# A change to a kernel

A Trainium2 kernel in raw Bass. Each change is traced through the code before it is run; then its result is given, and at the end why.

## The inputs

From the reference program:

~~~python
D_MODEL = 2048
BATCH = 1
SEQ = 256
DEPTH = 1
DEC_BATCH = 8
DEC_SEQ = 4
PAST_LEN = 256
PAGE_SIZE = 128
HEAD_DIM = 128
N_HEADS_TOTAL = D_MODEL // HEAD_DIM
N_HEADS_B = N_HEADS_TOTAL // 2
N_GROUPS_A = N_HEADS_TOTAL - N_HEADS_B
W_B = N_HEADS_B * HEAD_DIM
W_A = N_GROUPS_A * HEAD_DIM
D_MIX = W_A + W_B
CHUNK = 128
MOBA_BLOCK = 256
MOBA_TOPK = 3
MOBA_GATHER_ROWS = 64
NUM_BUCKETS = 32
MAX_DISTANCE = 1024
CONV_W = 3
D_FF = ((8 * D_MODEL // 3 + 127) // 128) * 128
ALPHA = (2 * DEPTH) ** 0.25
BETA = (8 * DEPTH) ** -0.25
LN_EPS = 1e-5
NEG_INF = -1e30
kernel_name = 'hymba_gmlp_moba_convffn_decoder_step'
_drawn_inputs = setup_inputs
def setup_inputs(seed: int = 0) -> dict:
    key = jax.random.key(seed)
    ks = jax.random.split(key, 32)
    f32 = jnp.float32
    n_pages = PAST_LEN // PAGE_SIZE
    n_used = DEC_BATCH * n_pages
    n_phys = n_used + max(1, n_used // 4)
    def nrm(k, shape, s):
        return jax.random.normal(k, shape, f32) * s
    page_table = jax.random.permutation(ks[0], n_phys)[:n_used].reshape(DEC_BATCH, n_pages).astype(jnp.int32)
    return {
        'x_prompt': nrm(ks[1], (BATCH, SEQ, D_MODEL), 1.0),
        'x_sample': nrm(ks[2], (DEC_BATCH, DEC_SEQ, D_MODEL), 1.0),
        'cache_k': nrm(ks[3], (DEPTH, n_phys, PAGE_SIZE, N_HEADS_B, HEAD_DIM), 1.0),
        'cache_v': nrm(ks[4], (DEPTH, n_phys, PAGE_SIZE, N_HEADS_B, HEAD_DIM), 1.0),
        'state_ffn_conv': nrm(ks[5], (DEPTH, DEC_BATCH, CONV_W - 1, 2 * D_FF), 1.0),
        'page_table': page_table,
        'c_prompt': nrm(ks[6], (BATCH, D_MODEL), 1.0),
        'c_sample': nrm(ks[7], (DEC_BATCH, D_MODEL), 1.0),
        'w_ada': nrm(ks[8], (DEPTH, D_MODEL, 6 * D_MODEL), 0.5 * D_MODEL ** -0.5),
        'b_ada': nrm(ks[9], (DEPTH, 6 * D_MODEL), 0.02),
        'w_in': nrm(ks[10], (DEPTH, D_MODEL, 3 * W_B + 2 * W_A), D_MODEL ** -0.5),
        'ln_sgu_g': 1.0 + nrm(ks[11], (DEPTH, W_A), 0.1),
        'ln_sgu_b': nrm(ks[12], (DEPTH, W_A), 0.02),
        'w_s': nrm(ks[13], (DEPTH, N_GROUPS_A, CHUNK, CHUNK), CHUNK ** -0.5),
        'b_s': 1.0 + nrm(ks[14], (DEPTH, N_GROUPS_A, CHUNK), 0.1),
        'rel_bias': nrm(ks[15], (NUM_BUCKETS, N_HEADS_B), 0.5),
        'norm_a_g': 1.0 + nrm(ks[16], (DEPTH, W_A), 0.1),
        'norm_b_g': 1.0 + nrm(ks[17], (DEPTH, W_B), 0.1),
        'w_out': nrm(ks[18], (DEPTH, D_MIX, D_MODEL), BETA * D_MIX ** -0.5),
        'ln1_g': 1.0 + nrm(ks[19], (DEPTH, D_MODEL), 0.1),
        'ln1_b': nrm(ks[20], (DEPTH, D_MODEL), 0.02),
        'w_up': nrm(ks[21], (DEPTH, D_MODEL, 2 * D_FF), D_MODEL ** -0.5),
        'w_conv': nrm(ks[22], (DEPTH, CONV_W, 2 * D_FF), CONV_W ** -0.5),
        'b_conv': nrm(ks[23], (DEPTH, 2 * D_FF), 0.02),
        'w_down': nrm(ks[24], (DEPTH, D_FF, D_MODEL), BETA * D_FF ** -0.5),
        'ln2_g': 1.0 + nrm(ks[25], (DEPTH, D_MODEL), 0.1),
        'ln2_b': nrm(ks[26], (DEPTH, D_MODEL), 0.02),
    }
def setup_inputs(seed=0):
    import zlib
    import numpy as np
    out = dict(_drawn_inputs(seed))
    spreads = {}
    factors = {'ln_sgu_b': 2.905,
     'b_s': 6.115,
     'norm_a_g': 5.522,
     'norm_b_g': 5.584,
     'ln1_b': 2.878,
     'b_conv': 8.0,
     'ln2_b': 2.907}
    for name, (base, spread) in spreads.items():
        noise = np.random.default_rng([zlib.crc32(name.encode()), seed]).standard_normal(out[name].shape)
        drawn = base * np.exp(spread * noise) if base else spread * noise
        out[name] = __import__('jax').numpy.asarray(drawn.astype(out[name].dtype))
    for name, factor in factors.items():
        out[name] = (out[name] * factor).astype(out[name].dtype)
    return out
~~~

## The kernel

This version passes the check below. Parts that the changes do not touch are left out, as marked.

~~~python
import math
from contextlib import ExitStack
import concourse.bass as bass
import numpy as np
from concourse import mybir
F32 = mybir.dt.float32
F32R = mybir.dt.float32r
I32 = mybir.dt.int32
ALU = mybir.AluOpType
ACT = mybir.ActivationFunctionType
AX = mybir.AxisListType
P = 128
D = 2048
SEQ = 256
NSEQ, TOK = 8, 4
SAMP = NSEQ * TOK
ROWS = SEQ + SAMP
HEADS = 8
PAST = 256
PAGES = 2
FF = 5504
KT = D // P
FT = FF // P
BUCKETS, MAXDIST = 32, 1024
ALPHA = 2.0 ** 0.25
EPS = 1e-5
NEG = -1e30
SCALE = float(P) ** -0.5
UW = SEQ + 2 + NSEQ * (TOK + 2)
CW = UW - 2
TABLES = 1 + 4 * TOK
OUT_BANKS = (2, 3)
MODS = 9
SLAB = 2 * 4 * P
RING = 4
AHEAD = 3
IN_GROUPS = 10
CHUNKS = [(0, 2), (2, 2), (4, 4), (8, 4), (12, 4)]
LAST = len(CHUNKS) - 1
LAST_ORDER = [8, 9, 6, 7, 4, 5, 0, 1, 2, 3]
def group_of(c, p):
    return LAST_ORDER[p] if c == LAST else p
IN_SLABS = [(c, g, half) for c, (_, nk) in enumerate(CHUNKS) for g in range(IN_GROUPS) for half in range(nk // 2)]
IN_N = len(IN_SLABS)
UP_GROUPS = [8, 8, 5]
S_IN = 0
S_OUT = S_IN + IN_N
S_UP = [S_OUT + 32, S_OUT + 128, S_OUT + 224]
S_DN = [S_UP[0] + 64, S_UP[1] + 64, S_UP[2] + 48]
def slab_columns(s):
    tail = S_UP[2] + 40 <= s < S_DN[2] or (s >= S_DN[2] and (s - S_DN[2]) % 6 == 5)
    return SLAB // 2 if tail else SLAB
TD_OUT = 3 * IN_GROUPS * len(CHUNKS)
TD_OUT_B = TD_OUT + 8
TD_UP = [TD_OUT_B + 3 * n for n in (4, 16, 28)]
TD_DN = [TD_OUT_B + 3 * 12, TD_OUT_B + 3 * 24, TD_OUT_B + 3 * 33 + 1]
GROUPS_BEFORE = [0, 8, 16]
ADA_STEPS = 16
A_UP = 160
A_LATE = 116
G1, SH2, SC2, G2 = 32, 48, 64, 80
HALF = 8
ADA_RING, BURST = 8, 4
MOD_UNITS = [(0, HALF, 0, 16), (8, HALF, 2, 18), (16, 16, 4, 20), (32, 16, 8, 24), (48, 16, G1, G1 + 4), (64, 16, 12, 28),
             (80, 16, G1 + 8, G1 + 12), (96, 16, SH2, SH2 + 4), (112, 16, SC2, SC2 + 4), (128, 16, SH2 + 8, SH2 + 12),
             (144, 16, SC2 + 8, SC2 + 12)]
GATE_UNITS = (4, 6)
# ... lines 68 to 74 stand in the diff
def ada_turn_of(a):
# ... lines 76 to 82 stand in the diff
V_SB = V_SG + HEADS
V_ALL = V_SB + HEADS
C_ID, C_TRI, C_M32, C_MP, C_MN, C_BD = 0, 128, 256, 512, 544, 576
C_ALL = 608
REL_MAX = PAST + TOK - 1
REL_N = REL_MAX + 1 + 127
def buckets(n):
    nf = np.maximum(n, 1).astype(np.float32)
    half = BUCKETS // 2
    large = half + (np.log(nf / np.float32(half)) / np.float32(math.log(MAXDIST / half)) * np.float32(half)).astype(np.int32)
    return np.where(n < half, n, np.minimum(large, BUCKETS - 1))
def shape_constants():
    c = np.zeros((P, C_ALL), np.float32)
    i = np.arange(P)
    c[:, C_ID:C_ID + P] = np.eye(P)
    c[:, C_TRI:C_TRI + P] = i[None, :] >= i[:, None]
    own = (np.arange(SAMP)[None, :] // TOK == np.arange(NSEQ)[:, None]).astype(np.float32)
    c[:, C_M32:C_M32 + NSEQ * SAMP] = own.reshape(1, -1)
    mine = (i[:, None] % SAMP) // TOK == np.arange(SAMP)[None, :] // TOK
    c[:, C_MP:C_MP + SAMP] = mine
    c[:, C_MN:C_MN + SAMP] = np.where(mine, 0.0, NEG)
    j = np.arange(SAMP)
    c[:SAMP, C_BD:C_BD + SAMP] = j[None, :] % TOK >= j[:, None] % TOK
    rel = REL_MAX - np.arange(REL_N)
    hot = np.zeros((BUCKETS + 1, REL_N), np.float32)
    hot[np.where(rel >= 0, buckets(np.maximum(rel, 0)), BUCKETS), np.arange(REL_N)] = 1.0
    return c, hot
SBUF_BYTES = 212800
class Steps:
    def __init__(self, eng, sem):
        self.eng, self.sem, self.n, self.it, self.per, self.start = eng, sem, 0, None, 0, 0
    def link(self, ins):
        self.n += 1
        ins.then_inc(self.sem, 1)
        self.eng.wait_ge(self.sem, self.n if self.it is None else self.it * self.per + self.n)
    def enter(self, it, per):
        self.it, self.per, self.start = it, per, self.n
    def leave(self, iterations):
        assert self.n - self.start == self.per, (self.n - self.start, self.per)
        self.n += self.per * (iterations - 1)
        self.it = None
def decoder_layer_program(nc, io, n_phys):
    with ExitStack() as ctx:
        base = (nc.sbuf_base + 31) // 32 * 32
        ctx.enter_context(nc.sbuf_tensor("arena", [P, SBUF_BYTES // 4], F32))
        top = 0
        def place(name, shape, dt=F32, over=None):
            nonlocal top
            size = (4 * int(np.prod(shape[1:])) + 31) // 32 * 32
            offset = top if over is None else over
            if over is None:
                top += size
            assert offset + size <= SBUF_BYTES - 32, (name, offset + size)
            return nc.alloc_sbuf_tensor_at(name, shape, dt, offset=base + offset), offset
        T = KT * ROWS
        xT, _ = place("xT", [P, T])
        hH, o_h = place("hH", [P, T], F32R)
        hL, o_hl = place("hL", [P, T], F32R)
        modT, _ = place("modT", [P, 96 * MODS])
        vec, _ = place("vec", [P, V_ALL])
        cst, _ = place("cst", [P, C_ALL])
        ones, _ = place("ones", [P, P])
        cT, _ = place("cT", [P, KT * 32])
        raw, _ = place("raw", [P, RING * SLAB])
        wH, _ = place("wH", [P, RING * SLAB], F32R)
        wL, _ = place("wL", [P, RING * SLAB], F32R)
        ada, _ = place("ada", [P, RING * 1024])
        adaS, _ = place("adaS", [P, 512])
# ... lines 151 to 153 left out
        small, _ = place("small", [P, 160])
        cw, _ = place("cw", [P, 16])
        pages, _ = place("pages", [1, 16], I32)
        S4, o_s4 = place("S4", [P, 4 * ROWS])
        RN, _ = place("RN", [P, 2 * ROWS], over=o_s4)
# ... lines 159 to 164 left out
        mix, _ = place("mix", [P, 32 * ROWS], F32R, over=o_proj)
        adaX, _ = place("adaX", [P, 2 * 1024], over=o_h + 4 * H_SLOTS * ROWS)
        adaY, _ = place("adaY", [P, 2 * 1024], over=o_hl + 4 * H_SLOTS * ROWS)
        H32, _ = place("H32", [P, 4 * ROWS], over=o_v)
        hot, _ = place("hot", [BUCKETS + 1, REL_N], over=o_vn)
        rbias, _ = place("rbias", [BUCKETS + 1, HEADS], over=o_vn + 1568)
        bvec, _ = place("bvec", [HEADS, 2 * REL_N], over=o_vn + 1632)
        RR, _ = place("RR", [P, 2 * ROWS], over=o_vas)
        VA0, _ = place("VA0", [P, 1024], over=o_h)
        VA1, _ = place("VA1", [P, 1024], over=o_hl)
        Lp, _ = place("Lp", [P, 2 * 384], over=o_va)
        Pp, _ = place("Pp", [P, 2 * 384], over=o_va + 3072)
        PTp, _ = place("PTp", [P, 2 * 384], over=o_va + 6144)
        BS, _ = place("BS", [P, 1024], over=o_vn)
        SG, _ = place("SG", [SAMP, 1024], over=o_s4)
        SH, _ = place("SH", [SAMP, 1024], over=o_past)
        SBi, _ = place("SBi", [P, 2 * ROWS], over=o_h)
        E4, _ = place("E4", [P, 2 * TOK], over=o_h + 2304)
        Qm, _ = place("Qm", [P, 2 * 256], over=o_h + 2336)
        Ls, _ = place("Ls", [P, 2 * ROWS], over=o_h + 4608)
        PTs, _ = place("PTs", [P, 4 * P], over=o_h + 6912)
        TB, _ = place("TB", [P, HEADS * 256], over=o_h + 9216)
        PN, _ = place("PN", [SAMP, 2 * P], over=o_h + 17408)
        KV0, _ = place("KV0", [P, 2048], over=o_hl + 9216)
        KV1, _ = place("KV1", [P, 2048], over=o_hl)
        PTm, _ = place("PTm", [P, 2 * 512], over=o_ws)
        OS, _ = place("OS", [P, 2 * P], over=o_bd)
        top = region
        ffH, _ = place("ffH", [P, 16 * ROWS], F32R)
        ffL, _ = place("ffL", [P, 16 * ROWS], F32R)
        U, _ = place("U", [P, 4 * UW])
        CV, o_cv = place("CV", [P, 4 * CW])
        SA, o_sa = place("SA", [P, 2 * CW])
        Ff, _ = place("Ff", [P, 2 * ROWS])
        E, _ = place("E", [P, 2 * FT * 18])
        DG, _ = place("DG", [P, 6 * P], over=o_cv)
        H2, _ = place("H2", [P, 4 * ROWS], over=o_sa)
# ... lines 202 to 208 left out
        ada_in = [sem(f"ada_in{i}") for i in range(ADA_RING)]
# ... lines 210 to 298 left out
        def _(pe):
# ... lines 300 to 316 left out
            def ada_slab(slot, turn, k, copies, bank=6):
                if k == 0:
                    pe.wait_ge(adaS_ready, copies)
                pe.wait_ge(ada_in[slot], turn * 16 + 16)
# ... lines 321 to 325 left out
            def ada_half_slab(slot, turn, j, copies, bank):
                if j == 0 and copies:
                    pe.wait_ge(adaS_ready, copies)
                pe.wait_ge(ada_in[slot], turn * 16 + 16)
# ... lines 330 to 336 left out
            def ada_next(a):
                q = max(u for u in range(len(MOD_UNITS)) if MOD_UNITS[u][0] <= a)
                first, n, _, _ = MOD_UNITS[q]
                step = ada_half_slab if n == HALF else ada_slab
                if a == MOD_UNITS[2][0]:
                    released(pe, "bias")
                if a == MOD_UNITS[U_SC2][0]:
                    released(pe, "s PN")
                step(a % ADA_RING, ada_turn_of(a), a - first, max(q - 1, 0) if q < U_SC2 else q, ada_bank(q))
            def bursts_after(i):
                for a in range(ada_through(i - 1), ada_through(i)):
                    ada_next(a)
                if i in TURN_AT:
                    q = TURN_AT[i]
                    ada_turn(q, ("turn", q), blocks=1 if MOD_UNITS[q][1] == HALF else 2)
            def ada_turn(copies, job, it=0, per=0, blocks=2, bank=7):
                pe.wait_ge(adaS_ready, copies + 1)
                b = take(pe, job, bank, it, per)
                for j in range(blocks):
                    mm = nc.tensor.transpose(b[:, j * P:(j + 1) * P], adaS[:, j * P:(j + 1) * P], ident)
                fill(mm, job)
# ... lines 358 to 396 left out
            for a in range(HALF):
                ada_next(a)
            pe.wait_ge(small_in, 16 * 2)
            ada_turn(0, ("turn", 0), blocks=1)
            for i, (c, g, half) in enumerate(IN_SLABS):
# ... lines 402 to 486 left out
            def out_slab(n):
                g, j = divmod(n, 2)
                pe.wait_ge(m_split, 4 * j + 4)
                products(S_OUT + n, n, lambda kk: mix_hi(4 * j + kk), lambda kk: mix_lo(4 * j + kk), OUT_BANKS, j == 0, j == 1, ktiles=4,
                         taking=lambda t: take(pe, ("out a", g, t), OUT_BANKS[t]))
                bursts_after(S_OUT + n)
# ... lines 493 to 520 left out
                for kt in range(2):
                    mm = nc.tensor.transpose(b[:, (2 * hh + kt) * P:(2 * hh + kt + 1) * P], Ls[:, hh * ROWS + kt * P:hh * ROWS + (kt + 1) * P], ident)
            fill(mm, "s PT")
            b = take(pe, "s PN", 6)
            for hh in range(2):
                mm = nc.tensor.transpose(b[0:SAMP, hh * P:(hh + 1) * P], Ls[:, hh * ROWS + PAST:(hh + 1) * ROWS], ident)
            fill(mm, "s PN")
            attend(HEADS - 1)
            out_slab(8)
            take(pe, "O 0", 0)
            take(pe, "O 1", 1)
            past_values(0)
            sum_squares("sum b", 7, 2, 8, 0, SEQ)
            past_values(1)
            out_slab(9)
            past_values(2)
            out_slab(10)
            past_values(3)
            out_slab(11)
            past_values(4)
            past_values(5)
            out_slab(12)
            past_values(6)
            past_values(7)
            released(pe, "s PN")
            for h in range(HEADS):
                hh, hq = divmod(h, 4)
                mm = nc.tensor.matmul(ps[32 * hq:32 * hq + 32, hh, 0:P], PN[0:SAMP, hh * P + 32 * hq:hh * P + 32 * hq + 32],
                                      Vn[0:SAMP, h * P:(h + 1) * P], start=False, stop=True)
                if h == 3:
                    fill(mm, "O 0")
            fill(mm, "O 1")
            out_slab(13)
            released(pe, "O 0")
            released(pe, "O 1")
            b = take(pe, "OT", 5)
            nc.tensor.transpose(b[:, 0:P], OS[:, 0:P], ident)
            fill(nc.tensor.transpose(b[:, P:2 * P], OS[:, P:2 * P], ident), "OT")
            out_slab(14)
            sum_squares("sum s", 4, 3, 8, SEQ, ROWS)
            out_slab(15)
            def turn_rows(g, ln):
                pe.wait_ge(s4_ready, 4 * ln + g + 1)
                for r, bank in enumerate((4, 5, 7)):
                    n = P if r < 2 else SAMP
                    b = take(pe, ("rows", ln, g, r), bank)
                    for t in range(4):
                        mm = nc.tensor.transpose(b[0:n, t * P:(t + 1) * P], tile(S4, t, r * P, r * P + n), ident)
                    fill(mm, ("rows", ln, g, r))
            def spread_rows(ln):
                pe.wait_ge(diag_ready, ln + 1)
                for j in range(2):
                    b = take(pe, ("ln", ln, j), 4 + j)
                    for r in range(3):
                        n = P if r < 2 else SAMP
                        mm = nc.tensor.matmul(b[:, r * P:r * P + n], ones[0:n, :], DG[0:n, (2 * r + j) * P:(2 * r + j) * P + n],
                                              start=True, stop=True)
                    fill(mm, ("ln", ln, j))
            for g in range(4):
                for j in range(4):
                    if g == 0 and j == 0:
                        pe.wait_ge(m_split, 17)
                    products(S_OUT + 16 + 4 * g + j, j, lambda kk: mix_hi(8 + 2 * j + kk), lambda kk: mix_lo(8 + 2 * j + kk),
                             range(4), j == 0, j == 3, taking=lambda t: take(pe, ("out", g, t), t))
# ... lines 585 to 600 stand in the diff
                    pe.wait_ge(h2_ready, j // 2 + 1)
                    products(s + j, i0 + j, lambda kk: tile(hH, 2 * j + kk), lambda kk: tile(hL, 2 * j + kk),
                             banks, j == 0, j == 7, taking=lambda t: take(pe, (job, banks[t]), banks[t], it, per))
                    if units is not None and j % BURST == BURST - 1:
                        for k in range(i0 + j - BURST + 1, i0 + j + 1):
                            ada_slab(k % RING, units * 4 + ada_turn_of(A_UP + k), k, units + Q_UP)
            def after_loop(banks, per, iterations):
                for bank in banks:
                    taken[bank] += per * (iterations - 1)
            for ph in range(3):
                if ph == 0:
                    with pe.Fori(0, 2) as u:
                        up_group(u * 16 + S_UP[0], 0, ("up", 0, "a"), u, 2, units=u)
                        up_group(u * 16 + S_UP[0] + 8, 8, ("up", 0, "b"), u, 2, units=u)
                        ada_turn(u + Q_UP, ("turn up",), u, 1)
                    after_loop(range(4), 2, 2)
                    after_loop([7], 1, 2)
                    done[7] += 1
                    with pe.Fori(0, 4) as g:
                        up_group(g * 8 + S_UP[0] + 32, 0, ("up", 0, "c"), g, 1)
                    after_loop(range(4), 1, 4)
                else:
                    with pe.Fori(0, UP_GROUPS[ph]) as g:
                        up_group(g * 8 + S_UP[ph], 0, ("up", ph), g, 1)
                    after_loop(range(4), 1, UP_GROUPS[ph])
                if ph == 2:
                    up_group(S_UP[2] + 40, 0, ("up tail",), 0, 0, halves=1)
                if ph < 2:
                    with pe.Fori(0, 4) as g:
                        for j in range(8):
                            pe.wait_ge(ff_ready, GROUPS_BEFORE[ph] + j + 1)
                            products(g * 8 + S_DN[ph] + j, j, lambda kk: tile(ffH, 2 * j + kk), lambda kk: tile(ffL, 2 * j + kk),
                                     range(4), j == 0, j == 7, taking=lambda t: take(pe, ("down", ph, t), t, g, 1))
                    after_loop(range(4), 1, 4)
                else:
                    for g in range(4):
                        for j in range(6):
                            if g == 0:
                                pe.wait_ge(ff_ready, GROUPS_BEFORE[2] + j + 1)
                            products(S_DN[2] + 6 * g + j, 6 * g + j, lambda kk: tile(ffH, 2 * j + kk),
                                     lambda kk: tile(ffL, 2 * j + kk), range(4), j == 0, j == 5, ktiles=2 if j < 5 else 1,
                                     taking=lambda t: take(pe, ("down", 2, g, t), t))
                            if g and j == 2:
                                turn_rows(g - 1, 1)
                    turn_rows(3, 1)
                    spread_rows(1)
        @block.sync
        def _(sp):
            def load(s, source, index, slot, cols=SLAB):
                if not isinstance(s, int) or s >= RING:
                    sp.wait_ge(split_done, s - RING + 1)
                src = source[bass.ds(index, 1), :, :].rearrange("a p c -> (a p) c") if not isinstance(index, int) else source[index, :, :]
                sp.dma_start(raw[:, slot * SLAB:slot * SLAB + cols], src).then_inc(raw_in[slot], 16)
            def load_ada(a, slot):
                if not isinstance(a, int) or a >= A_UP:
                    sp.wait_ge(ada_used, a - RING + 1)
                elif a >= ADA_RING:
                    sp.wait_ge(ada_used, a - ADA_RING + 1)
                src = io["w_ada"][bass.ds(a, 1), :, :].rearrange("a p c -> (a p) c") if not isinstance(a, int) else io["w_ada"][a, :, :]
                sp.dma_start(ada_slot(slot), src).then_inc(ada_in[slot], 16)
            for a in range(HALF):
                load_ada(a, a)
            for s in range(RING):
                load(s, io["w_in"], s, s)
            issued = HALF
            for i in range(-1, S_UP[0]):
                limit = ada_through(i - 2) + (BURST if i < 2 else ADA_RING)
                if i < S_OUT + 15:
                    limit = min(limit, A_LATE)
                if issued <= A_LATE < limit:
                    sp.wait_ge(kv_used, 2 * NSEQ)
                for a in range(issued, limit):
                    load_ada(a, a % ADA_RING)
                issued = max(issued, limit)
                s = i + 5
                if s < S_OUT:
                    load(s, io["w_in"], s, s % RING)
                elif s < S_UP[0]:
                    load(s, io["w_out"], s - S_OUT, s % RING)
                elif s < S_UP[0] + AHEAD:
                    load(s, io["w_up"], s - S_UP[0], s % RING)
            for a in range(issued, A_UP):
                load_ada(a, a % ADA_RING)
            with sp.Fori(0, 2) as u:
                for i in range(16):
                    load(u * 16 + (S_UP[0] + i + AHEAD), io["w_up"], u * 16 + (i + AHEAD), (i + AHEAD) % RING)
                    load_ada(u * 16 + (A_UP + i), i % RING)
            def stream(s0, source, index0, n):
                with sp.Fori(0, n // 4) as m:
                    for j in range(4):
                        load(m * 4 + (s0 + j), source, m * 4 + (index0 + j), (s0 + j) % RING)
                for j in range(n // 4 * 4, n):
                    load(s0 + j, source, index0 + j, (s0 + j) % RING)
            stream(S_UP[0] + 35, io["w_up"], 35, 29)
            stream(S_DN[0], io["w_down"], 0, 32)
            stream(S_UP[1], io["w_up"], 64, 64)
            stream(S_DN[1], io["w_down"], 32, 32)
            stream(S_UP[2], io["w_up"], 128, 40)
            for j in range(8):
                load(S_UP[2] + 40 + j, io["w_up_tail"], j, j % RING, SLAB // 2)
            for g in range(4):
                for j in range(6):
                    s = S_DN[2] + 6 * g + j
                    if j < 5:
                        load(s, io["w_down"], 64 + 5 * g + j, s % RING)
                    else:
                        load(s, io["w_down_tail"], g, s % RING, SLAB // 2)
        @block.scalar
        def _(act):
            def eps_col(i):
                return small[:, 140 + i:141 + i]
            def hi(s, n4, slot, cols=SLAB):
                act.wait_ge(raw_in[slot], n4 * 16 + 16)
                if not isinstance(s, int) or s >= RING:
                    act.wait_ge(used, s - RING + 1)
                o = slot * SLAB
                nc.scalar.activation(wH[:, o:o + cols], raw[:, o:o + cols], ACT.Copy).then_inc(hi_done, 1)
            def hi_ahead(s0, n0, i):
                j = i + AHEAD
                hi(s0 + j, n0 + j // RING, j % RING)
            def ada_copy(upto, bank=6, turn=None, cols=256):
                act.wait_ge(ada_used, upto)
                if turn is not None:
                    filled(act, turn)
                nc.scalar.activation(adaS[:, 0:cols], ps[:, bank, 0:cols], ACT.Copy).then_inc(adaS_ready, 1)
            def unit_copy(q):
                a, n, _, _ = MOD_UNITS[q]
                ada_copy(a + n, ada_bank(q), ("turn", q - 1) if q else None, cols=P if n == HALF else 256)
            def h_hi(p):
                act.wait_ge(h32_ready, p + 1)
                nc.scalar.activation(tiles(hH, 2 * p % H_SLOTS, 2), tiles(H32, p % 2 * 2, 2), ACT.Copy).then_inc(hH_ready, 1)
            def gelu(k, p):
                in_done(act, p)
                v = proj[:, k * ROWS:(k + 4) * ROWS]
# ... lines 735 to 790 left out
            def out_step(n):
                hi_ahead(S_OUT, S_OUT // 4, n)
# ... lines 793 to 854 left out
                b = filled(act, "OT")
                rows = b[:, 0:256].rearrange("p (h c) -> p h c", h=8)
                nc.scalar.activation(tiles(proj, 8, 8, SEQ, ROWS), rows, ACT.Square).then_inc(sq_ready, 1)
                release(nc.scalar.activation(tiles(proj, 0, 8, SEQ, ROWS), rows, ACT.Copy), "OT")
                out_step(15)
                root(1, "sum s", SEQ, ROWS)
                act.wait_ge(m_ready, 5)
                nc.scalar.activation(tiles(mix, 8, 8, SEQ, ROWS), tiles(proj, 0, 8, SEQ, ROWS), ACT.Copy).then_inc(mH_ready, 1)
                out_step(16)
            act.dma_start(cT[:, :], io["cT"][:, :]).then_inc(c_in, 16)
            act.dma_start(xT[:, 0:4 * ROWS], io["xT"][:, 0:4 * ROWS]).then_inc(x_in, 16)
            act.wait_ge(c_in, 16)
            nc.scalar.activation(cT[:, :], cT[:, :], ACT.Silu).then_inc(c_silu, 1)
            unit_copy(0)
            hi(0, 0, 0)
            hi(1, 0, 1)
            h_hi(0)
            hi(2, 0, 2)
            for i in range(IN_N + 1):
                hi_ahead(0, 0, i)
                if i in TURN_AT:
                    unit_copy(TURN_AT[i])
                if i < IN_GROUPS:
                    for t in range(4):
                        k = 4 * i + t
                        if t < 3:
                            act.wait_ge(tile_done, 3 * i + t + 1)
                        else:
                            act.wait_ge(used, i + 1)
                        release(nc.scalar.activation(tile(proj, k), ps[:, k % 5, 0:ROWS], ACT.Copy), ("in", 0, k))
                if i == 7:
                    act.dma_start(xT[:, 4 * ROWS:], io["xT"][:, 4 * ROWS:]).then_inc(x_rest_in, 16)
                for late in (1, 2):
                    parts = PARTS.get(TURN_AT.get(i - late), ())
                    if len(parts) >= late:
                        h_hi(parts[late - 1])
                sgu_step(i)
            attention()
            def out_rest():
                for g in range(4):
                    for j in range(1, 5):
                        out_step(16 + 4 * g + j)
                        if S_OUT + 16 + 4 * g + j in TURN_AT:
                            unit_copy(TURN_AT[S_OUT + 16 + 4 * g + j])
                        if g and j == 1:
                            copy_sum(g - 1, 0)
            def copy_sum(g, ln):
                act.wait_ge(s4_ready, 4 * ln + g + 1)
                nc.scalar.activation(tiles(xT, 4 * g, 4), tiles(S4, 0, 4), ACT.Copy).then_inc(s4_copied, 1)
            out_rest()
            def normalise(ln, scale_at, bias_at):
                copy_sum(3, ln)
                act.wait_ge(ln_var, ln + 1)
                nc.scalar.activation(small[:, 130:133], small[:, 126:129], ACT.Sqrt, bias=eps_col(1)).then_inc(ln_sd, 1)
                b = filled(act, ("ln", ln, 0))
                release(nc.scalar.activation(RN[:, 0:ROWS], b[:, 0:ROWS], ACT.Copy), ("ln", ln, 0))
                def affine(b4):
                    if ln and b4 == 3:
                        act.wait_ge(last_centred, 1)
                    else:
                        act.wait_ge(xn_ready, 4 * ln + b4 + 1)
                    for k in range(4 * b4, 4 * b4 + 4):
                        y = nc.scalar.activation(tile(xT, k), tile(xT, k), ACT.Identity, scale=vec[:, scale_at + k:scale_at + k + 1],
                                                 bias=vec[:, bias_at + k:bias_at + k + 1])
                    y.then_inc(x1_ready, 1)
# ... lines 920 to 927 stand in the diff
                for t in range(4):
                    s, c = (SC2 + 4 * b4 + t) * MODS, (SH2 + 4 * b4 + t) * MODS
                    y = nc.scalar.activation(tile(H2, t, 0, SEQ), tile(xT, 4 * b4 + t, 0, SEQ), ACT.Identity,
                                             scale=modT[:, s:s + 1], bias=modT[:, c:c + 1])
                y.then_inc(h2_prompt, 1)
                act.wait_ge(h2_prompt, b4 + 1)
                act.wait_ge(h2_32, b4 + 1)
                nc.scalar.activation(tiles(hH, 4 * b4, 4), tiles(H2, 0, 4), ACT.Copy).then_inc(h2H, 1)
                affine(b4)
            def up_rows(G, job, it, s_last, td, halves=2):
                banks = [0, 1, 2, 3] if halves == 2 else [0, 2]
                act.wait_ge(conv_ready, G * 2 + 2)
                act.wait_ge(tails_ready, G + 1)
                act.wait_ge(pads_set, 1)
                for n, t in enumerate(banks):
                    if n < len(banks) - 1:
                        act.wait_ge(tile_done, td + (n + 1))
                    else:
                        act.wait_ge(used, s_last + 1)
                    o = t * UW
                    nc.scalar.activation(U[:, o + 2:o + 2 + SEQ], ps[:, t, 0:SEQ], ACT.Copy)
                    release(nc.scalar.activation(spread(U[:, o + SEQ + 4:o + SEQ + 5], [TOK + 2, NSEQ], [1, TOK]),
                                                 ps[:, t, SEQ:ROWS].rearrange("p (n t) -> p n t", t=TOK), ACT.Copy), (job, t))
            def up_silu(G, gg, halves=2):
                act.wait_ge(conv_ready, G * 2 + 3)
                w = halves * CW
                nc.scalar.activation(SA[:, 0:w], CV[:, 0:w], ACT.Silu).then_inc(silu_ready, 1)
                act.wait_ge(ff32_ready, G + 1)
                nc.scalar.activation(tiles(ffH, gg * 2, halves), tiles(Ff, 0, halves), ACT.Copy).then_inc(ffH_ready, 1)
            for ph in range(3):
                s0, td, G0 = S_UP[ph], TD_UP[ph], GROUPS_BEFORE[ph]
                if ph == 0:
                    with act.Fori(0, 2) as u:
                        for i in range(1, 17):
                            half = i // 8 - 1
                            if i == 16:
                                act.wait_ge(bank_full[7], u + JOBS[("turn up",)][1])
                                ada_copy(u * 16 + (A_UP + 16))
                            if i % 8 == 0:
                                up_rows(u * 2 + half, ("up", 0, "ab"[half]), u, u * 16 + (s0 + i - 1), u * 6 + (td + 3 * half))
                            hi_ahead(u * 16 + s0, u * 4 + s0 // 4, i)
                            if i % 8 == 0:
                                up_silu(u * 2 + half, u * 2 + half)
                    s1, count, G1st, job, td = s0 + 32, 4, 4, ("up", 0, "c"), td + 12
                else:
                    s1, count, G1st, job = s0, UP_GROUPS[ph], G0, ("up", ph)
                with act.Fori(0, count) as g:
                    for i in range(1, 9):
                        if i == 8:
                            up_rows(g + G1st, job, g, g * 8 + (s1 + 7), g * 3 + td)
                        hi_ahead(g * 8 + s1, g * 2 + s1 // 4, i)
                        if i == 8:
                            up_silu(g + G1st, g + (G1st - G0))
                if ph == 2:
                    for i in range(1, 9):
                        s = S_UP[2] + 40 + i + AHEAD
                        if i == 8:
                            up_rows(G0 + 5, ("up tail",), 0, S_UP[2] + 47, td + 15, halves=1)
                        hi(s, s // 4, s % 4, slab_columns(s))
                        if i == 8:
                            up_silu(G0 + 5, 5, halves=1)
                if ph < 2:
                    with act.Fori(0, 4) as g:
                        for i in range(1, 9):
                            hi_ahead(g * 8 + S_DN[ph], g * 2 + S_DN[ph] // 4, i)
# ... lines 993 to 1002 left out
            for b4 in range(4):
                affine(b4)
                act.wait_ge(x1_ready, 4 + b4 + 1)
                act.dma_start(io["yT"][:, b4 * 4 * ROWS:(b4 + 1) * 4 * ROWS], xT[:, b4 * 4 * ROWS:(b4 + 1) * 4 * ROWS]).then_inc(stored, 16)
            act.wait_ge(stored, 16 * 4)
        @block.vector
        def _(dve):
# ... lines 1010 to 1015 left out
            def mod_finish(job, bases, it=0, gate=False, n=4):
# ... lines 1017 to 1021 left out
                for q, base_tile in enumerate(bases):
# ... lines 1023 to 1141 left out
            mod_finish(("turn", 0), (0, 16), n=2)
# ... lines 1143 to 1148 left out
            for i in range(IN_N + 1):
# ... lines 1150 to 1168 left out
                if i in TURN_AT:
                    q = TURN_AT[i]
                    _, n, first, second = MOD_UNITS[q]
                    mod_finish(("turn", q), (first, second), gate=q in GATE_UNITS, n=2 if n == HALF else 4)
# ... lines 1173 to 1181 left out
            lo(S_OUT + AHEAD, AHEAD)
# ... lines 1183 to 1232 left out
            def out_step(n):
                lo(S_OUT + n + AHEAD, (n + AHEAD) % RING)
            def accumulate_out(g):
                for t, bank in enumerate(OUT_BANKS):
                    tile_filled(t, TD_OUT + g, S_OUT + 2 * g + 1, 2)
# ... lines 1238 to 1337 left out
                    dve.wait_ge(s4_copied, 4 * ln + g)
                for t in range(4):
                    tile_filled(t, td, s_last)
                    n = gate_tile + 4 * g + t
                    vec_tt(by_seq(tiles(S4, t, 1, SEQ, ROWS), 1), by_seq(ps[:, t:t + 1, SEQ:ROWS], 1), mods(n, 1)[1], ALU.mult)
                    ins = vec_stt(tile(S4, t, 0, SEQ), ps[:, t, 0:SEQ], modT[:, n * MODS:n * MODS + 1], tile(xT, 4 * g + t, 0, SEQ),
                                  ALU.mult, ALU.add)
                    release(ins, job(t))
                released(dve, job(3))
                vec_tt(tiles(S4, 0, 4, SEQ, ROWS), tiles(S4, 0, 4, SEQ, ROWS), tiles(xT, 4 * g, 4, SEQ, ROWS), ALU.add).then_inc(s4_ready, 1)
            def row_statistics(g, ln):
                for r in range(3):
                    n, job = P if r < 2 else SAMP, ("rows", ln, g, r)
                    b = filled(dve, job)
                    release(nc.vector.bn_stats(small[0:n, 50 + 24 * r + 6 * g:56 + 24 * r + 6 * g], b[0:n, :]), job)
            def normalise(ln):
                row_statistics(3, ln)
                released(dve, ("rows", ln, 3, 2))
                for r in range(3):
                    n = P if r < 2 else SAMP
                    ins = nc.vector.bn_aggr(small[0:n, 134 + 2 * r:136 + 2 * r], small[0:n, 50 + 24 * r:74 + 24 * r])
                steps.link(ins)
                nc.vector.tensor_copy(small[:, 126:129], spread(small[:, 135:136], [2, 3])).then_inc(ln_var, 1)
                dve.wait_ge(ln_sd, ln + 1)
                steps.link(nc.vector.reciprocal(small[:, 142:145], small[:, 130:133]))
                steps.link(vec_stt(small[:, 145:148], spread(small[:, 134:135], [2, 3]), -1.0, small[:, 142:145], ALU.mult, ALU.mult))
                for r in range(3):
                    n = P if r < 2 else SAMP
                    for j in range(2):
                        ins = vec_ts(DG[0:n, (2 * r + j) * P:(2 * r + j) * P + n], ident[0:n, 0:n],
                                     small[0:n, 142 + 3 * j + r:143 + 3 * j + r], None, ALU.mult)
                ins.then_inc(diag_ready, 1)
                b = filled(dve, ("ln", ln, 1))
                dve.wait_ge(s4_copied, 4 * ln + 4)
                release(nc.vector.tensor_copy(RN[:, ROWS:2 * ROWS], b[:, 0:ROWS]), ("ln", ln, 1))
                released(dve, ("ln", ln, 0))
                released(dve, ("ln", ln, 1))
            def centre(b4, ln):
                x = tiles(xT, 4 * b4, 4)
                steps.link(vec_tt(x, x, spread(RN[:, 0:1], [0, 4], [1, ROWS]), ALU.mult))
                vec_tt(x, x, spread(RN[:, ROWS:ROWS + 1], [0, 4], [1, ROWS]), ALU.add).then_inc(xn_ready, 1)
            def unit_finish(q):
                _, _, first, second = MOD_UNITS[q]
                mod_finish(("turn", q), (first, second))
                if q in (U_SC2, U_SC2B):
                    released(dve, ("turn", q))
                    fold_norm(q == U_SC2B)
            for g in range(4):
                for j in range(1, 5):
                    if j == 4:
                        residual(g, 0, lambda t: ("out", g, t), G1, TD_OUT_B + 3 * g, S_OUT + 19 + 4 * g)
                    out_step(16 + 4 * g + j)
                    if g and j == 2:
                        row_statistics(g - 1, 0)
                    if S_OUT + 16 + 4 * g + j in TURN_AT:
                        unit_finish(TURN_AT[S_OUT + 16 + 4 * g + j])
            normalise(0)
            centre(0, 0)
            for b4 in range(4):
                samp, x = by_seq(tiles(H2, 0, 4, SEQ, ROWS), 4), by_seq(tiles(xT, 4 * b4, 4, SEQ, ROWS), 4)
                dve.wait_ge(xn_ready, b4 + 1)
                if b4:
                    dve.wait_ge(h2_ready, b4)
                steps.link(vec_tt(samp, x, mods(SC2 + 4 * b4, 4)[1], ALU.mult))
# ... lines 1402 to 1409 stand in the diff
                dve.wait_ge(past_ready, G + 1)
                for pair in range(2):
                    both = [2 * pair, 2 * pair + 1][:halves]
                    for t in both:
                        released(dve, (job, t), it)
                    cv, u = lambda t: CV[:, t * CW:(t + 1) * CW], lambda t, d: U[:, t * UW + d:t * UW + d + CW]
                    for t in both:
                        ins = vec_ts(cv(t), u(t, 0), cw[:, 4 * t:4 * t + 1], cw[:, 4 * t + 3:4 * t + 4], ALU.mult, ALU.add)
                    steps.link(ins)
                    for t in both:
                        ins = vec_stt(cv(t), u(t, 1), cw[:, 4 * t + 1:4 * t + 2], cv(t), ALU.mult, ALU.add)
                    steps.link(ins)
                    for t in both:
                        ins = vec_stt(cv(t), u(t, 2), cw[:, 4 * t + 2:4 * t + 3], cv(t), ALU.mult, ALU.add)
                    ins.then_inc(conv_ready, 1)
            def gated(G, gg, halves):
                dve.wait_ge(silu_ready, G + 1)
                dve.wait_ge(conv_ready, G * 2 + 4)
                a, v = SA[:, 0:halves * CW].rearrange("p (k c) -> p k c", k=halves), CV[:, 2 * CW:(2 + halves) * CW].rearrange("p (k c) -> p k c", k=halves)
                rows = lambda x: spread(x[:, :, SEQ + 2:SEQ + 3], [CW, halves], [TOK + 2, NSEQ], [1, TOK])
                vec_tt(tiles(Ff, 0, halves, 0, SEQ), a[:, :, 0:SEQ], v[:, :, 0:SEQ], ALU.mult)
                vec_tt(by_seq(tiles(Ff, 0, halves, SEQ, ROWS), halves), rows(a), rows(v), ALU.mult).then_inc(ff32_ready, 1)
                dve.wait_ge(ffH_ready, G + 1)
                vec_tt(tiles(ffL, gg * 2, halves), tiles(Ff, 0, halves), tiles(ffH, gg * 2, halves).bitcast(F32),
                       ALU.subtract).then_inc(ff_ready, 1)
            def accumulate(g, ph, td, s_last):
                S4d = tiles(S4, 0, 4, SEQ, ROWS)
                for t in range(4):
                    tile_filled(t, td, s_last)
                    if t == 0:
                        dve.wait_ge(x1_ready, 4)
                        nc.vector.tensor_copy(small[:, 148:152], spread(modT[:, bass.ds(g * (4 * MODS) + G2 * MODS, 1)], [MODS, 4])).then_inc(dve_step, 1)
                        steps.n += 1
                    gates = spread(modT[:, bass.ds(g * (4 * MODS) + ((G2 + t) * MODS + 1), 1)], [MODS, 1], [1, NSEQ], [0, TOK])
                    vec_tt(by_seq(S4d[:, t:t + 1, :], 1), by_seq(ps[:, t:t + 1, SEQ:ROWS], 1), gates, ALU.mult)
                    if t == 0:
                        dve.wait_ge(dve_step, g + steps.n)
                    x = xT[:, bass.ds(g * (4 * ROWS) + t * ROWS, SEQ)]
                    release(vec_stt(x, ps[:, t, 0:SEQ], small[:, 148 + t:149 + t], x, ALU.mult, ALU.add), ("down", ph, t))
                released(dve, ("down", ph, 3), g)
                x = tiles(xT, g * 4, 4, SEQ, ROWS)
                vec_tt(x, x, S4d, ALU.add)
            for ph in range(3):
                s0, G0 = S_UP[ph], GROUPS_BEFORE[ph]
                if ph == 0:
                    with dve.Fori(0, 2) as u:
                        steps.enter(u, 9)
                        for i in range(1, 17):
                            if i % 8 == 0:
                                convolve(u * 2 + i // 8 - 1, ("up", 0, "ab"[i // 8 - 1]), u, 2)
                            lo(u * 16 + (s0 + i + AHEAD), (i + AHEAD) % RING)
                            if i % 8 == 0:
                                gated(u * 2 + i // 8 - 1, u * 2 + i // 8 - 1, 2)
                        mod_finish(("turn up",), (u * 8 + G2, u * 8 + (G2 + 4)), u, gate=True)
                        steps.leave(2)
                    loops = [(4, s0 + 32, 4, ("up", 0, "c"))]
                else:
                    loops = [(UP_GROUPS[ph], s0, G0, ("up", ph))]
                for count, s1, G1st, job in loops:
                    with dve.Fori(0, count) as g:
                        steps.enter(g, 4)
                        for i in range(1, 9):
                            if i == 8:
                                convolve(g + G1st, job, g, 2)
                            lo(g * 8 + (s1 + i + AHEAD), (i + AHEAD) % RING)
# ... lines 1475 to 1477 left out
                if ph == 2:
                    for i in range(1, 9):
                        s = S_UP[2] + 40 + i + AHEAD
# ... lines 1481 to 1505 left out
            for b4 in range(3):
                centre(b4, 1)
        @block.gpsimd
        def _(pool):
# ... lines 1510 to 1539 left out
            pool.wait_ge(ada_used, MOD_UNITS[U_SC2][0])
# ... lines 1541 to 1614 left out
def kernel(**inputs):
# ... lines 1616 to 1644 left out
        _, n, first, second = unit
# ... lines 1646 to 1648 left out
    units = MOD_UNITS + [(0, ADA_STEPS, n, n + 4) for n in (G2, G2 + 8)]
# ... lines 1650 to 1695 left out
~~~

## The check

Each version is built for the chip and then run in the instruction-level simulator with its race detector on. The run must end, and the outputs must be finite and agree with the reference within bounds. A version can fail by a data race, a semaphore race, a deadlock, NaN or inf, wrong values, a read of memory that it has not written, or a refusal by the build. The simulator fills memory that was never written with NaN and refuses most reads of bytes that still belong to an earlier tile.

## Change 1, to the kernel above

~~~diff
--- before.py
+++ after.py
@@ -68,7 +68,7 @@
 U_LAST_IN, U_SC2, U_SH2B, U_SC2B = 7, 8, 9, 10
 Q_UP = 11
 PARTS = {1: (1,), 2: (2, 3), 3: (4, 5), 5: (6, 7)}
-BURSTS = [2, 5, 8, 11, 14, 16] + [19 + 5 * k // 2 for k in range(20)] + [S_OUT + 15] + [S_OUT + 17 + 2 * k for k in range(7)]
+BURSTS = [2, 5, 8, 11, 14, 16] + [19 + 5 * k // 2 for k in range(20)] + [S_OUT + 15] + [S_OUT + 16 + 4 * k // 3 for k in range(11)]
 H_SLOTS = 8
 def ada_through(i):
     return HALF + BURST * sum(b <= i for b in BURSTS)
@@ -76,7 +76,7 @@
     return a // ADA_RING if a < A_UP else A_UP // ADA_RING + (a - A_UP) // RING
 def ada_bank(q):
     return 5 + q % 2 if q < U_SC2 else 6
-UNIT_END = {q: min(i for i in range(-1, S_UP[0]) if ada_through(i) >= a + n) for q, (a, n, _, _) in enumerate(MOD_UNITS) if 0 < q < U_SC2B}
+UNIT_END = {q: min(i for i in range(-1, S_UP[0]) if ada_through(i) >= a + n) for q, (a, n, _, _) in enumerate(MOD_UNITS) if q}
 TURN_AT = {UNIT_END[q] + 1: q for q in UNIT_END}
 V_ADA, V_G1, V_B1, V_NA, V_NB, V_G2, V_B2, V_CONV = 0, 96, 112, 128, 136, 144, 160, 176
 V_SG = V_CONV + 4 * 2 * FT
@@ -585,16 +585,8 @@
                     bursts_after(S_OUT + 16 + 4 * g + j)
                     if g and j == 1:
                         turn_rows(g - 1, 0)
-            a = MOD_UNITS[U_SC2B][0]
-            for k in range(4):
-                ada_next(a + k)
             turn_rows(3, 0)
-            for k in range(4, 8):
-                ada_next(a + k)
             spread_rows(0)
-            for k in range(8, 16):
-                ada_next(a + k)
-            ada_turn(U_SC2B, ("turn", U_SC2B))
             def up_group(s, i0, job, it, per, halves=2, units=None):
                 banks = [0, 1, 2, 3] if halves == 2 else [0, 2]
                 for j in range(8):
@@ -920,8 +912,6 @@
                 return affine
             affine = normalise(0, V_G1, V_B1)
             for b4 in range(4):
-                if b4 == 1:
-                    unit_copy(U_SC2B)
                 act.wait_ge(xn_ready, b4 + 1)
                 if b4:
                     act.wait_ge(h2_ready, b4)
@@ -1402,8 +1392,6 @@
                 vec_tt(samp, samp, mods(SH2 + 4 * b4, 4)[1], ALU.add).then_inc(h2_32, 1)
                 if b4 < 3:
                     centre(b4 + 1, 0)
-                if b4 == 1:
-                    unit_finish(U_SC2B)
                 dve.wait_ge(h2H, b4 + 1)
                 vec_tt(tiles(hL, 4 * b4, 4), tiles(H2, 0, 4), tiles(hH, 4 * b4, 4).bitcast(F32), ALU.subtract).then_inc(h2_ready, 1)
             def convolve(G, job, it, halves):
~~~

### Trace

1. The hunks, in order.
 - `BURSTS`: the last term changes from 7 entries `S_OUT + 17 + 2 * k` to 11 entries `S_OUT + 16 + 4 * k // 3`. Through `ada_through` this feeds PE, SP, `UNIT_END` and `TURN_AT`.
 - `UNIT_END`: `0 < q < U_SC2B` becomes `if q`, so unit 10 gets a turn index as well.
 - PE: the hand-written unit 10 around `turn_rows(3, 0)` and `spread_rows(0)` goes (16 `ada_next`, one `ada_turn`; banks 6 and 7, `adaS_ready`, `ada_in`, `ada_used`).
 - ACT: `unit_copy(U_SC2B)` at `b4 == 1` goes (reads bank 6, writes `adaS`).
 - DVE: `unit_finish(U_SC2B)` at `b4 == 1` goes (bank 7, `modT`, `fold_norm`).

2. The constants. `CHUNKS` give 1+1+2+2+2 = 8 half-slabs times 10 groups, so `IN_N` = 80, `S_OUT` = 80 and `S_UP[0]` = 112. The new entries, with 4k//3 = 0,1,2,4,5,6,8,9,10,12,13, are 96,97,98,100,101,102,104,105,106,108,109. The number of bursts is 6+20+1+11 = 38, so `ada_through` ends at 8+152 = 160 = `A_UP`. Before the change it was 34 bursts, ending at 144. Every one of the 160 early slabs is thus consumed on PE exactly once, and removing the 16 explicit calls is consistent.

3. Values of `ada_through`: 112 at 66, 116 at 95, 120 at 96, 124 at 97, 128 at 98, 132 at 100, 136 at 101, 140 at 102, 144 at 104, 148 at 105, 152 at 106, 156 at 108, 160 at 109. `UNIT_END` is therefore 98, 104 and 109 for units 8, 9 and 10, with turns at 99, 105 and 110. ACT and DVE walk `S_OUT + 16 + 4 * g + j` with j in 1..4, that is 97..112, so all three turns are reached on all three engines.

4. Does bank 6 get overwritten before its copy? Unit 10 opens at a=144, in the burst after slab 105, and `pe.wait_ge(adaS_ready, copies)` has copies = 10, which means units 0..9 are copied. ACT makes copy 9 in its step 105 after `ada_used` 144, which the burst at 104 reaches. `hi` of slab 108 in that step needs `used` ≥ 105, met after slab 104. No cycle there; the `adaS_ready` wait closes it.

5. Do takes and releases of bank 7 agree in order? PE: turn 8 (99), rows 0 (101), turn 9 and then rows 1 (105), rows 2 (109), turn 10 (110), rows 3. DVE: `unit_finish(8)` at 99, `row_statistics(0)` at 102, `unit_finish(9)` at 105, statistics 1 at 106, then statistics 2 followed by `unit_finish(10)` at 110, and statistics 3 in `normalise`. The sequences match. The bodies of `take` and `release` are left out, but no inversion appears in the printed calls.

6. Does the removed `unit_copy` carry a wait that protected `hH`? `adaX` lies at byte `4 * H_SLOTS * ROWS` of `hH`, that is tiles 8 to 15, which the h2 copies at `b4` 2 and 3 overwrite. Previously `ada_copy(160)` preceded them on ACT. Now the same wait, `act.wait_ge(ada_used, upto)` with 160, stands at step 110, earlier in the same stream. For slabs below 160 the order is kept.

7. `adaS` reuse: copy 10 does `filled(act, ("turn", 9))` first, and PE fills turn 9 at 105. The up loop then waits on `bank_full[7]`. Nothing is lost.

8. Now SP, which reads the new `BURSTS` though its own text is unchanged. Its loop is `for i in range(-1, S_UP[0])`, last i = 111, with `limit = ada_through(i - 2) + (BURST if i < 2 else ADA_RING)`. The only clamp is `min(limit, A_LATE)` for i < 95. First late trips: i=95 gives 112+8 = 120 and takes the `kv_used` wait; i=97 gives 124; i=98 gives 128. Middle trip: i=106 gives 144+8 = 152. i=108 gives 152+8 = 160, and i=109 gives 160 again.

9. What do the last two trips give? i=110: `ada_through(108)` = 156, limit 164. i=111: `ada_through(109)` = 160, limit 168. Both exceed `A_UP` = 160. Before the change i=111 gave 144+8 = 152, so `for a in range(issued, A_UP)` supplied the rest and the limit never passed 160. No printed line clamps it now.

10. Follow i=110: `load_ada(160..163, 0..3)`. The branch `a >= A_UP` waits `ada_used` ≥ a-3, that is 157, 158, 159, 160. PE reaches 160 after slab 109, so these four are issued. Slot 0 held a=152, already consumed, so no overwrite arises here.

11. Follow i=111: `load_ada(164, 4)` waits `ada_used` ≥ 164-4+1 = 161. Who raises it past 160? PE has no `ada_next` left; the next users are the `ada_slab` calls in `up_group`, under `if units is not None and j % BURST == BURST - 1`, first at j=3. The increment line in `ada_slab` is left out; one per slab is implied by unit copies waiting on `a + n` and ring waits on `a - ADA_RING + 1`.

12. Can PE reach that point? At j=3 `products(s + j, ...)` for slab 112+3 = 115 comes before the `ada_slab` calls. Who loads slab 115? In the SP loop `s = i + 5`, loaded while `s < S_UP[0] + AHEAD` = 115, so slab 114 at i=109 is the last. At i=110, s=115 fails the test. Slab 115 is loaded by the first instruction of `with sp.Fori(0, 2) as u`, `load(u * 16 + (S_UP[0] + i + AHEAD), ...)` with i=0, behind the blocked wait on the same SP stream.

13. Could slab 115 be computed without that load? ACT's `hi` for it does `act.wait_ge(raw_in[slot], n4 * 16 + 16)` with slot 3 and n4 = 28, that is 464. Earlier loads into slot 3 are slabs 3, 7, ..., 111: 28 loads, 448. The wait cannot pass, so the high half of slab 115 never exists. The inside of `products` is left out, yet it must use that half.

14. The cycle: SP waits for `ada_used` 161, which needs PE past slab 115; PE needs ACT's split of 115; ACT needs `raw_in[3]` = 464; that DMA stands after SP's wait. No schedule escapes it, since every link is a fixed position in one engine's stream.

15. Does anything fail earlier? The surplus loads of 160..163 are ordered behind their slots' readers. Loading them a second time in the Fori, which would upset `ada_in` counts, is never reached. `fold_norm` is left out and cannot be judged. The forecast is a hang around slab 115 of the first up-projection, after the output projection, certain on every schedule.

Verdict before the run: it deadlocks (chance of passing: 3 in 100).

### Result

The version deadlocked.

~~~text
DeadlockException: Deadlock detected!
simulate(): machine quiescent with 17 timeline(s) still parked — deadlock:
  core 0 I-11082: parked on SemWait { wait: SyncWait { sync_type: semaphore, id: 112, ant_name: Some("hi_done"), wait_mode: sem_ge_imm, wait_value: Some(116), wait_reg: None }, receive_overhead_ns: 7 }
  core 0 I-12722: parked on SemWait { wait: SyncWait { sync_type: semaphore, id: 125, ant_name: Some("bank_free0"), wait_mode: sem_ge_reg, wait_value: None, wait_reg: Some("Pool_tmp_12719") }, receive_overhead_ns: 8 }
  core 0 I-4686: parked on SemWait { wait: SyncWait { sync_type: semaphore, id: 181, ant_name: Some("diag_ready"), wait_mode: sem_ge_imm, wait_value: Some(1), wait_reg: None }, receive_overhead_ns: 12 }
[cut]
~~~

## Trying a fix

Steps 9 to 14 found it: `limit` passes `A_UP`. `hi_done` 116 is slab 115's missing high half, needed by the DVE's low half. The DVE never reaches `normalise(0)`, so the PE parks earlier than step 12 says, on `diag_ready` 1. Clamping `limit` leaves 160 onward to the `Fori`.

~~~diff
--- before.py
+++ after.py
@@ -657,5 +657,5 @@
             issued = HALF
             for i in range(-1, S_UP[0]):
-                limit = ada_through(i - 2) + (BURST if i < 2 else ADA_RING)
+                limit = min(ada_through(i - 2) + (BURST if i < 2 else ADA_RING), A_UP)
                 if i < S_OUT + 15:
                     limit = min(limit, A_LATE)
~~~

With the clamp, i=108 issues the last early slabs, up to 159, and i=109 to 111 add none, so the sync stream reaches slab 115's load. Slabs 160 to 191 are then loaded once each, in the slots and turns that the matrix engine expects. Copies, turns and row transposes keep one order on banks 6 and 7. The remaining risk is a second fault in left-out bodies such as `fold_norm`, now called earlier; that weighs little. Chance of passing: 88 in 100.

The patched version passed the check.

The run confirms that the cap removes the deadlock and that no second fault appears under the check, `fold_norm` included; the patched version was not run on a chip. The patch cures the fault and gives up nothing of the change: slabs 160 to 191 stay with the `Fori`. The paragraph before the patch says without reserve that the wait for 116 belongs to the DVE's low half. That is inferred, since the body of `lo` is left out.

## Why change 1 failed

What decides the case comes from the code: each engine's stream runs in order, and here a wait stands ahead of the load that would let it be met. The Trainium skill, in "Debugging Trainium Hangs", lists unsatisfiable semaphore waits as a cause of hangs, so a chip would hang too. The starting kernel had the same uncapped line, but its limit ended at 144 + 8 = 152, below `A_UP`.

The trace in hindsight. Steps 8 to 11 decided it: 164, 168 and the wait for 161 all recount correctly, as do 464 and 448 in step 13.

Step 14, "PE needs ACT's split of 115", misses the live link: PE is stopped earlier, in `spread_rows(0)`, because `normalise(0)` stands behind the `out_step(32)` in which DVE is held. Step 15, "a hang around slab 115 of the first up-projection", names the right slab but places the hang too late: PE never reaches `up_group`, and the split of slab 115 stalls in the last output-projection step.

Step 11 inferred the unseen `ada_used` increment; the hang fits one per slab. Step 5 rested on unprinted `take` and `release`. The patched version settles the doubts there and about `fold_norm`, within the simulator. Step 15's double load of 160 to 163 is absent from it, through the cap.

To carry over. When a schedule table that feeds several engines is extended, recompute every look-ahead limit derived from it on the last trips: a prefetch bound that passes the end of its phase can wait on consumption that depends on a load queued behind it in the same stream.
